# A change to a kernel

A Trainium2 kernel in Tile. Each change is traced through the code before it is run; then its result is given, and at the end why.

## The inputs

From the reference program:

~~~python
D_MODEL = 1024
BATCH = 1
SEQ = 1024
DEPTH = 2
CTX_LEN = 256
GRID_W = 64
N_EVEN = (DEPTH + 1) // 2
N_ODD = DEPTH // 2
A_GROUPS = 4
A_GROUP_DIM = 128
A_WIDTH = A_GROUPS * A_GROUP_DIM
A_CHUNK = 128
B_HEADS = 4
B_HEAD_DIM = 128
B_WIDTH = B_HEADS * B_HEAD_DIM
B_CONV = 3
GDN_CHUNK = 64
AB_SPLITS = (A_WIDTH, 2 * A_WIDTH, 2 * A_WIDTH + 3 * B_WIDTH, 2 * A_WIDTH + 4 * B_WIDTH,
             2 * A_WIDTH + 4 * B_WIDTH + 2 * B_HEADS)
AB_IN = 2 * A_WIDTH + 4 * B_WIDTH + 4 * B_HEADS
AB_MIX = A_WIDTH + B_WIDTH
C_HEADS = 8
C_NOPE = 128
C_ROPE = 64
C_VDIM = 128
C_Q_LORA = 384
C_KV_LORA = 256
C_IN = C_Q_LORA + C_KV_LORA + C_ROPE
Q_BLOCK = 128
ROPE_THETA = 10000.0
D_FF = 2816
FFN_CONV = 3
EPS = 1e-6
kernel_name = 'hybrid_gmlp_gdn_mla_convffn_prefix'
~~~

The reference program's inputs, by name, type and shape:

~~~text
x: float32 [1, 1024, 1024]
c: float32 [1, 1024]
ctx: float32 [1, 256, 1024]
c_ctx: float32 [1024]
ada_w: float32 [2, 1024, 6144]
ada_b: float32 [2, 6144]
norm1_g: float32 [2, 1024]
norm2_g: float32 [2, 1024]
ab_w_in: float32 [1, 1024, 3088]
a_ln_g: float32 [1, 512]
a_ln_b: float32 [1, 512]
a_ws: float32 [1, 4, 128, 128]
a_bs: float32 [1, 4, 128]
b_conv_w: float32 [1, 3, 1536]
b_a_log: float32 [1, 2, 4]
b_dt_bias: float32 [1, 2, 4]
b_norm_g: float32 [1, 128]
ab_w_out: float32 [1, 1024, 1024]
mla_w_in: float32 [1, 1024, 704]
mla_q_norm_g: float32 [1, 384]
mla_kv_norm_g: float32 [1, 256]
mla_w_uq: float32 [1, 384, 1536]
mla_w_ukv: float32 [1, 256, 2048]
mla_w_out: float32 [1, 1024, 1024]
ffn_w_up: float32 [2, 1024, 5632]
ffn_conv_w: float32 [2, 3, 5632]
ffn_w_down: float32 [2, 2816, 1024]
final_g: float32 [1024]
~~~

## The kernel

This version passes the check below. Parts that the changes do not touch are left out, as marked.

~~~python
import math
from contextlib import ExitStack
import concourse.bass as bass
import concourse.tile as tile
from concourse import mybir
F32 = mybir.dt.float32
F32R = mybir.dt.float32r
AF = mybir.ActivationFunctionType
ALU = mybir.AluOpType
AX = mybir.AxisListType
PSUM = bass.MemoryType.PSUM
DRAM = bass.MemoryType.DRAM
P = 128
D = 1024
KD = D // P
SEQ = 1024
CTX = 256
NT = SEQ + CTX
NC = NT // P
# ... lines 20 to 22 left out
NH = 4
CHN = [(0, 256), (256, 512), (768, 512)]
ROUNDS = [[0, 1, 2, 9], [3, 8, 4, 7], [5, 6]]
# ... lines 26 to 28 left out
QLT = 3
KVT = 2
# ... lines 31 to 37 left out
def drain(*gens):
    for g in gens:
        for _ in g:
            pass
def weave(main, fill, n=1, rest=True):
    for _ in main:
        for _ in range(n):
            next(fill, None)
    if rest:
        drain(fill)
# ... lines 48 to 59 left out
        for _ in g:
            yield
class Kern:
    def stream(self, pool, srcs, shape, tag, eng, bufs_raw=2, bufs=2):
        made = {}
        def get(i):
            if i not in made and i < len(srcs):
                made[i] = self.weights(pool, srcs[i], shape, tag, eng, bufs_raw, bufs)
            return made.get(i)
        return get
    def __init__(self, nc, tc, I, out, dbg=None):
        self.nc, self.tc, self.I, self.out, self.dbg = nc, tc, I, out, dbg or {}
# ... lines 72 to 84 left out
    def bank(self, name="b"):
        return self.ps.tile([P, 512], F32, tag="b", name=name)
    def cast(self, eng, dst, src):
        nc = self.nc
        if eng == "act":
            nc.scalar.activation(dst, src, AF.Copy)
        elif eng == "pool":
            nc.gpsimd.tensor_scalar(dst, src, 1.0, 0.0, op0=ALU.mult, op1=ALU.add)
        else:
            nc.vector.tensor_copy(dst, src)
    def split(self, hi, lo, src, eng):
        self.cast(eng, hi, src)
        self.nc.vector.tensor_tensor(lo, src, f(hi), ALU.subtract)
    def mm3(self, ps, ws, xs, first=True, last=True):
# ... lines 99 to 104 left out
    def weights(self, pool, src, shape, tag, eng, bufs_raw=2, bufs=2):
        nc = self.nc
        raw = pool.tile(shape, F32, tag=tag + "r", name=tag + "r", bufs=bufs_raw)
# ... lines 108 to 118 left out
    def rnorm(self, tmp, xs, cn, d, res):
        nc = self.nc
        g = min(4, len(xs))
        ps = self.bank("nsum")
        last = {i % g: i for i in range(len(xs))}
        for i, x in enumerate(xs):
            sq = tmp("sq")[:, :cn]
# ... lines 126 to 141 left out
    def rsqrt(self, r, m, t):
        nc = self.nc
        self.act(t, m, AF.Ln)
        self.act(r, t, AF.Exp, scale=-0.5)
        nc.scalar.activation(t, r, AF.Square)
        nc.vector.scalar_tensor_tensor(out=t, in0=t, scalar=-0.5, in1=m, op0=ALU.mult, op1=ALU.mult)
        nc.vector.scalar_tensor_tensor(out=r, in0=t, scalar=1.5, in1=r, op0=ALU.add, op1=ALU.mult)
    def affine(self, t, k, gs, sh, hi, lo):
        self.nc.scalar.activation(t, t, AF.Identity, scale=gs[:, k:k + 1], bias=sh[:, k:k + 1])
# ... lines 151 to 159 left out
    def ada(self, pool, tag, l, tiles, bufs):
        nc = self.nc
        last, m = None, None
        def finish(u, m):
            ps = self.bank("adat")
            for t in range(4):
                nc.tensor.transpose(ps[:, t * P:(t + 1) * P], m[:, t * P:(t + 1) * P], self.ident)
            md = self.mod[l][:, 4 * u:4 * u + 4, :]
            nc.vector.tensor_reduce(md, ps.rearrange("p (t g r) -> p t r g", t=4, g=4)[:, :, 0:2, :],
                                    axis=AX.X, op=ALU.add)
            nc.vector.tensor_tensor(md, md, bc(self.adab[:, l, 4 * u:4 * u + 4], 2, 2), ALU.add)
# ... lines 171 to 205 left out
    def ffn(self, l, hv, xv, segs, cs, first, g2, G, fill=None, tail=None):
# ... lines 207 to 210 left out
        with ExitStack() as es:
            wp = es.enter_context(tc.tile_pool(name="ffw", bufs=2))
# ... lines 213 to 228 left out
            def up(ci, chunks, pump):
# ... lines 230 to 233 left out
                def group(half, c0, cn):
                    raw, y = raws[half], ys[half]
# ... lines 236 to 264 left out
            def wdown(ci, tag):
                raw = wp.tile([P, D], F32, tag="wur", name="wdr", bufs=3)
# ... lines 267 to 277 left out
            for gi, g in enumerate(groups):
# ... lines 279 to 287 left out
                for ci in g:
                    a = up(ci, first if ci == 0 else cs, pump)
                    if ci == g[-1]:
                        drain(prev)
# ... lines 292 to 296 left out
            if fill is not None:
                drain(fill)
            pend = iter(())
            for c0, cn in cs:
# ... lines 301 to 303 left out
                drain(pend)
                if tail is not None:
                    pend = tail(self.carve(sp, n), c0, cn)
                    next(pend)
            drain(pend)
    def carve(self, sp, n):
        a = sp.tile([P, n], F32, tag="raw", name="ca")
# ... lines 311 to 320 left out
    def conv_taps(self, y, raw, w, segs):
        nc = self.nc
        for s0, sn, _ in segs:
            e = s0 + sn
            nc.vector.scalar_tensor_tensor(out=y[:, s0 + 1:e], in0=raw[:, s0:e - 1], scalar=w[:, 0:1],
                                           in1=y[:, s0 + 1:e], op0=ALU.mult, op1=ALU.add)
            nc.vector.scalar_tensor_tensor(out=y[:, s0:e - 1], in0=raw[:, s0 + 1:e], scalar=w[:, 2:3],
                                           in1=y[:, s0:e - 1], op0=ALU.mult, op1=ALU.add)
    def proj(self, w, hh, hl, c0, cn):
        ps = self.bank("proj")[:, :cn]
# ... lines 331 to 333 left out
    def mixer0(self, l0c, gp):
        nc, tc, I, dr = self.nc, self.tc, self.I, self.dr
# ... lines 336 to 339 left out
        wp = tc.alloc_tile_pool(name="qkvw", bufs=2)
        with tc.tile_pool(name="x0", bufs=1, side="right") as xp:
# ... lines 342 to 344 left out
        get = self.stream(wp, [I["w_t"][ct] for ct in order], [P, KD, P], "wi", "pool", 3)
        kqp = tc.alloc_tile_pool(name="kq", bufs=1, side="right")
        kq = kqp.tile([P, 2, NH, NC, P], F32, name="kq")
        ada = self.ada(wp, "wir", 0, range(16, 48), 3)
        with tc.tile_pool(name="qkvs", bufs=2) as sp:
# ... lines 350 to 367 left out
        with tc.tile_pool(name="gpre", bufs=2) as sp:
            def chunks():
# ... lines 370 to 381 left out
                next(invs[done])
            weave(self.proj_u(get, 12, ug, hh, hl), chunks())
        self.dump("t4", dr["t4"])
        inv = chain(*invs)
        with tc.tile_pool(name="gmv", bufs=2) as sp:
            wv = [sp.tile([P, KD, 512], F32R, name=f"wv{a}", bufs=1) for a in "hl"]
            weave(self.gate(get, 16, range(2), ug, hh, hl), chain(self.spatial_weights(wp, wv), inv), 1, False)
            weave(self.spatial(sp, hh, hl, *wv), inv, 1, False)
        l0c.release()
        self.wo = tc.alloc_tile_pool(name="wo0", bufs=2, side="right")
        self.wo_get = self.stream(self.wo, [I["w_out0"][0, ot] for ot in range(KD)], [P, 4, P], "wo", "pool")
        self.yp = tc.alloc_tile_pool(name="y0", bufs=1, side="right")
        yh = self.yp.tile([P, 4, NT], F32R, name="yah")
        yl = self.yp.tile([P, 4, NT], F32R, name="yal")
        def ya():
            for c0 in range(0, NT, 256):
                t = self.yp.tile([P, 4, 256], F32, tag="yr", name="yr", bufs=2)
                nc.sync.dma_start(t, dr["ya"][:, :, c0:c0 + 256])
                yield
                self.split_y(yh[:, :, c0:c0 + 256], yl[:, :, c0:c0 + 256], t)
# ... lines 402 to 404 left out
        ug.release()
        bp.release()
        wp.release()
# ... lines 408 to 422 stand in the diff
        xs = []
        for c0, cn in CHN:
            x = xp.tile([P, KD, cn], F32, name=f"x0_{c0}")
            nc.sync.dma_start(x, I["x"][:, :, c0:c0 + cn])
            xs.append(x)
        for x, (c0, cn) in zip(xs, CHN):
            res = []
            drain(self.rnorm(tmps, [x[:, k, :] for k in range(KD)], cn, D, res))
            for k in range(KD):
                (nc.gpsimd if k % 3 == 2 else nc.vector).tensor_tensor(x[:, k, :], x[:, k, :], res[0], ALU.mult)
        drain(ada)
        self.consts()
        self.sh1, self.gs1 = self.modv(0, 0), self.gains(0, 1, self.ng[:, 0])
        for x, (c0, cn) in zip(xs, CHN):
            r = 1 if c0 < CTX else 0
            for k in range(KD):
                self.affine(x[:, k, :], k, self.gs1[:, r, :], self.sh1[:, r, :], hh[:, k, c0:c0 + cn],
# ... lines 440 to 446 stand in the diff
                for k in range(KD):
                    q = k % 4
                    nc.tensor.matmul(ps[32 * q:32 * q + 32, :cn], self.wab[:, k, :], f(h[:, k, c0:c0 + cn]),
                                     start=a == 0 and k < 4, stop=a == 1 and k >= 4, tile_position=(0, 32 * q),
                                     skip_group_check=True)
            nc.scalar.copy(abt[:, c0:c0 + cn], ps[:, :cn])
        yield
        ps = self.bank("abt")
        for c in range(NC):
            nc.tensor.matmul(ps[:, c * 16:(c + 1) * 16], abt[:, c * P:(c + 1) * P], self.sel, start=True, stop=True)
        nc.vector.tensor_copy(ab.rearrange("p c r -> p (c r)"), ps[:, :NC * 16])
        yield
    def products(self, get, i, hh, hl, evac):
        for n, (c0, cn) in enumerate(CHN):
            ps = self.proj(get(i), hh, hl, c0, cn)
            if n == 0:
                get(i + 1)
# ... lines 464 to 481 stand in the diff
            get(1)
            raws = [room(), room()]
            for c0, cn in CHN:
                for hd in range(2):
                    self.conv_evac(ct[hd], raws[hd], y[hd])(self.proj(get(hd), hh, hl, c0, cn), c0, cn)
                    yield
            get(2)
            for hd in range(2):
                finish(hd, raws[hd])
        for hd in range(2 if i0 == 0 else 0, NH):
            raw = room()
# ... lines 493 to 499 stand in the diff
            raw, y = [sp.tile([P, NT], F32, tag=t, name=t) for t in ("raw", "y")]
            for i, _ in enumerate(self.products(get, i0 + hd, hh, hl, self.conv_evac(ct, raw, y))):
                if i:
# ... lines 503 to 509 stand in the diff
    def gate(self, get, i0, cts, sp, hh, hl):
        nc = self.nc
        for ct in cts:
            def evac(ps, c0, cn):
                g = sp.tile([P, 512], F32, tag="u", name="gate")[:, :cn]
                self.act(g, ps, AF.Silu)
                nc.gpsimd.tensor_scalar(g, g, self.bng[:, 0:1], 0.0, op0=ALU.mult, op1=ALU.add)
                nc.sync.dma_start(self.dr["sg"][:, ct, c0:c0 + cn], g)
# ... lines 518 to 557 stand in the diff
            ps = self.bank("tt")
            for c in range(cc):
                nc.tensor.transpose(ps[:, c * P:(c + 1) * P], src[:, ci + c, :], self.ident)
            t = pool.tile([P, 4, P], F32, tag="tok", name="tok")[:, :cc, :]
            nc.scalar.copy(t.rearrange("p c i -> p (c i)"), ps[:, :cc * P])
            nc.sync.dma_start(dst[ci:ci + cc, :, hd, :].rearrange("c p d -> p c d"), t)
            yield
    def gates(self, sp, gp, ab):
        nc, tc, I = self.nc, self.tc, self.I
        room = lambda name, shape: sp.tile(shape, F32, name=name, tag=name, bufs=1)
        z = room("z", [P, NC, 8])
        nz = room("nz", [P, NC, 8])
        nc.vector.tensor_tensor(z, ab[:, :, 0:8], bc(self.gpar[:, 1, :], 1, NC), ALU.add)
# ... lines 571 to 575 left out
        nc.vector.tensor_tensor(z, z, nz, ALU.add)
        ea = room("ea", [P, 8])
        self.act(ea, self.gpar[:, 0, :], AF.Exp)
        la = room("la", [P, NC, 8])
        nc.vector.scalar_tensor_tensor(out=la, in0=z, scalar=-1.0, in1=bc(ea, 1, NC), op0=ALU.mult, op1=ALU.mult)
        self.beta = gp.tile([P, NC, 8], F32, name="beta")
# ... lines 582 to 594 left out
        ps = self.bank("cum")
# ... lines 596 to 612 left out
        ps = self.bank("gct")
# ... lines 614 to 617 left out
    def gdn_load(self, sp, c):
# ... lines 619 to 621 left out
        kq = sp.tile([P, 2, NH, P], F32, tag="kqc", name="kqc")
        nc.sync.dma_start(kq, self.dr["t4"][c, :, 0:2])
        return rb, kq
    def gdn_chunk(self, sp, c, rb, kq):
        nc, dr = self.nc, self.dr
        pss = []
        for h2 in range(2):
            ps = self.bank("gs")
            for j in range(2):
                h = 2 * h2 + j
                nc.tensor.matmul(ps[:, j * 256:(j + 1) * 256], kq[:, 0, h, :], kq[:, :, h, :], start=True, stop=True)
            pss.append(ps.rearrange("p (h a i) -> p h a i", h=2, a=2))
        dec = sp.tile([P, 8, P], F32, tag="dec", name="dec")
        na = sp.tile([P, 2, 2, 4, P], F32, tag="na", name="na")
# ... lines 636 to 639 left out
        nc.gpsimd.tensor_tensor(dec[:, 4:], dec[:, 4:], bc(self.mask[1], 1, 4), ALU.add)
        self.act(dec, dec, AF.Exp)
        for d in range(2):
            for h2 in range(2):
                i0 = 4 * d + 2 * h2
                nc.vector.tensor_tensor(na[:, d, 1, 2 * h2:2 * h2 + 2, :], pss[h2][:, :, 1, :], dec[:, i0:i0 + 2, :],
                                        ALU.mult)
            for h in range(4):
                i = 4 * d + h
                nc.vector.scalar_tensor_tensor(out=na[:, d, 0, h, :], in0=pss[h // 2][:, h % 2, 0, :],
                                               scalar=self.beta[:, c, i:i + 1], in1=dec[:, i, :],
                                               op0=ALU.mult, op1=ALU.mult)
        nc.sync.dma_start(dr["na"][c], na)
# ... lines 653 to 667 stand in the diff
        tmp = bp.tile([P, 256 + 16], F32, name="tmp", tag="tmp")
        nc.sync.dma_start(x[:npart], self.I["eye32"][:npart])
        self.cast("pool", nt[:half], nb[:half])
        self.cast("pool", nt[half:npart], nb[half:npart].rearrange("p m c -> p c m"))
        yield
        for j in range(31):
            ni, ncol = 31 - j, j + 1
            t = tmp[:npart, :ni * ncol].rearrange("p (i c) -> p i c", i=ni)
            nc.vector.tensor_tensor(t, bc(nt[:npart, j, j + 1:], 2, ncol), bc(x[:npart, j, :ncol], 1, ni), ALU.mult)
            nc.vector.tensor_tensor(x[:npart, j + 1:, :ncol], x[:npart, j + 1:, :ncol], t, ALU.subtract)
            if j % 4 == 3:
# ... lines 679 to 694 stand in the diff
            def evac(ps, c0, cn):
                u = sp.tile([P, 512], F32, tag="u", name="u")[:, :cn]
                nc.scalar.copy(u, ps)
                nc.sync.dma_start(self.dr["u"][:, ct, c0:c0 + cn], u)
            yield from self.products(get, i0 + ct, hh, hl, evac)
    def spatial(self, sp, hh, hl, wv, wl):
        nc, I, dr = self.nc, self.I, self.dr
        ps = self.bank("lnb")
# ... lines 703 to 706 left out
        nc.vector.tensor_tensor(bias, ps.rearrange("p (g i) -> p g i", g=4), bias, ALU.add)
        def tail(c, v):
# ... lines 709 to 713 left out
            nc.vector.tensor_scalar(rs, mv[:, 1:2], EPS, None, op0=ALU.add)
            nc.gpsimd.tensor_tensor(rs, rs, self.mhalf, ALU.pow)
            nc.vector.tensor_scalar(v, v, mv[:, 0:1], rs, op0=ALU.subtract, op1=ALU.mult)
        def mix(c, v, u):
            ps = self.bank("mix")
# ... lines 719 to 728 left out
        for c in range(NC):
# ... lines 730 to 733 left out
            self.mm3(ps, [(hh[:, k, t0:t0 + P], hl[:, k, t0:t0 + P]) for k in range(KD)],
                     [(wv[:, k, :], wl[:, k, :]) for k in range(KD)])
# ... lines 736 to 745 left out
    def gdn_scan(self, o):
        nc, tc, dr = self.nc, self.tc, self.dr
# ... lines 748 to 750 left out
        for i in range(2):
            e = gp.tile([P, 8, P], F32, name=f"E{i}")
            d1 = gp.tile([P, 4, 64], F32, name=f"D1{i}")
# ... lines 754 to 757 left out
        chunk = lambda d, s: s if d == 0 else ((1 - s) if s < 2 else 11 - s)
        hsl = [slice(0, 4), slice(4, 8)]
        T = {}
# ... lines 761 to 782 stand in the diff
        def prep(s):
            t = T[s]
# ... lines 785 to 790 stand in the diff
            for name, sc in (("ke", self.egc), ("kd", self.ekd)):
                for i in range(8):
                    nc.gpsimd.tensor_scalar(t[name][:, i, :], t4[:, i // 4, 1, i % 4, :], sc[:, cs[i // 4], i:i + 1], 0.0,
                                            op0=ALU.mult, op1=ALU.add)
            yield
            for d in range(2):
                next(mg)
                nc.vector.tensor_tensor(t["qg"][:, hsl[d], :], t["rb"][:, hsl[d], :], t4[:, d, 0], ALU.mult)
                yield
            drain(mg)
            yield
            for d in range(2):
                ps = self.bank("wt")
                for h in range(4):
                    i = 4 * d + h
                    nc.tensor.matmul(ps[:, h * P:(h + 1) * P], t["ke"][:, i, :], t["E"][:, i, :], start=True, stop=True)
                nc.scalar.activation(t["wt"][:, hsl[d], :].rearrange("p h i -> p (h i)"), ps, AF.Copy, scale=-1.0)
            yield
        drain(prep(0))
        S, outs = None, iter(())
        for s in range(NC):
            t = T.pop(s)
            cs, E, t4 = t["cs"], t["E"], t["t4"]
            nxt = prep(s + 1) if s + 1 < NC else iter(())
            vn = sp.tile([P, 8, P], F32, tag="vn", name="vn", bufs=1)
            Sn = sp.tile([P, 8, P], F32, tag="S", name="S")
            for d in range(2):
                ps = self.bank("vn")
                for h in range(4):
                    i = 4 * d + h
                    nc.tensor.matmul(ps[:, h * P:(h + 1) * P], E[:, i, :], t4[:, d, 2, h, :], start=True, stop=s == 0)
                    if s > 0:
                        nc.tensor.matmul(ps[:, h * P:(h + 1) * P], t["wt"][:, i, :], S[:, i, :], start=False, stop=True)
                nc.vector.tensor_tensor(vn[:, hsl[d], :], ps.rearrange("p (h i) -> p h i", h=4),
                                        bc(self.beta[:, cs[d], hsl[d]], 2, P), ALU.mult)
                if d == 0:
                    drain(outs)
                next(nxt, None)
            for d in range(2):
                ps = self.bank("su")
                for h in range(4):
                    i = 4 * d + h
                    hs = slice(h * P, (h + 1) * P)
                    nc.tensor.matmul(ps[:, hs], t["kd"][:, i, :], vn[:, i, :], start=True, stop=True)
                if s == 0:
                    nc.vector.tensor_copy(Sn[:, hsl[d], :].rearrange("p h i -> p (h i)"), ps)
                elif s + 1 < NC:
                    for h in range(4):
                        i = 4 * d + h
# ... lines 840 to 847 stand in the diff
                c = cs[d]
                ps = self.bank("oo")
                for h in range(4):
# ... lines 851 to 855 left out
                if any(chunk(1 - d, q) == c for q in range(s)):
                    nc.vector.tensor_tensor(o[:, :, c, :], pv, o[:, :, c, :], ALU.add)
                    done.append(c)
                else:
                    nc.scalar.activation(o[:, :, c, :], pv, AF.Copy)
                next(nxt, None)
            if s + 2 < NC:
                loads(s + 2)
            outs = self.gdn_out(sp, o, done)
            next(outs, None)
            S = Sn
        yield
        drain(outs)
# ... lines 869 to 871 left out
    def merge(self, sp, t):
        nc = self.nc
        E, D1, d2, nm = t["E"], t["D1"], t["d2"], t["nm"]
        mm = lambda ps, l, r: nc.tensor.matmul(ps, l, r, start=True, stop=True, skip_group_check=True)
        sl = lambda b, n=32: slice(n * b, n * b + n)
        v = lambda ap: ap.rearrange("p (a b) -> p a b", a=4)
        p0 = sp.tile([P, 2, 4, 32], F32, tag="p0", name="p0", bufs=1)
        pairs = [(0, True, 0, 1), (1, True, 3, 2), (0, False, 2, 3), (1, False, 1, 0)]
        for d, full, a, b in pairs:
# ... lines 881 to 887 stand in the diff
        yield
        for d, full, a, b in pairs:
            ps = self.bank("pa")
            A, B, hs = sl(a), sl(b), slice(4 * d, 4 * d + 4)
            for h in range(4):
                pp, ee = p0[B, 1 - full, h, :], E[B, 4 * d + h, B]
                mm(ps[A, sl(h)], pp, ee)
                if full:
                    mm(ps[B, sl(h)], ee, pp)
            nc.vector.tensor_scalar(E[A, hs, B], v(ps[A, :P]), -1.0, None, op0=ALU.mult)
            if full:
                nc.scalar.activation(D1[B, :, sl(a % 2)], v(ps[B, :P]), AF.Copy, scale=-1.0)
        yield
        p1 = sp.tile([P, 4, 64], F32, tag="p1", name="p1", bufs=1)
        for d in range(2):
            A, B = sl(d, 64), sl(1 - d, 64)
            ps = self.bank("pa")
            for h in range(4):
                mm(ps[B, sl(h, 64)], nm[A, d, h, B], D1[A, h, :])
            eng = nc.vector.tensor_copy if d else nc.scalar.copy
            eng(p1[B], v(ps[B, :256]))
        yield
        for d in range(2):
            A, B, hs = sl(d, 64), sl(1 - d, 64), slice(4 * d, 4 * d + 4)
            ps = self.bank("pa")
# ... lines 913 to 918 left out
    def gdn_out(self, sp, o, chunks):
# ... lines 920 to 922 left out
        for c in chunks:
            sq = sp.tile([P, 512], F32, tag="osq", name="osq")
# ... lines 925 to 929 left out
        for c, sq, sg in sqs:
# ... lines 931 to 940 left out
        for ot in range(KD):
# ... lines 942 to 954 left out
    def mla_in(self, hh, hl, ckh, ckl, krh, krl, cqh, cql):
        nc, tc, I = self.nc, self.tc, self.I
        with ExitStack() as es:
            rp = es.enter_context(tc.tile_pool(name="r1", bufs=1))
            wp = es.enter_context(tc.tile_pool(name="w1", bufs=2))
# ... lines 960 to 964 left out
            pend = iter(())
            get(0)
            get(1)
            for c0, cn in CHN:
                for t in range(KVT):
                    nc.scalar.copy(ckr[:, t, c0:c0 + cn], self.proj(get(t), hh, hl, c0, cn))
                drain(pend)
                pend = self.sub_norm(tmps, [ckr[:, t, c0:c0 + cn] for t in range(KVT)], cn, 256, self.kvg,
                                     lambda t, c0=c0, cn=cn: (ckh[:, t, c0:c0 + cn], ckl[:, t, c0:c0 + cn]))
                next(pend)
            for t in range(QLT):
                for i, (c0, cn) in enumerate(LAT):
# ... lines 977 to 979 left out
                    drain(pend)
                    if t == QLT - 1:
                        pend = self.sub_norm(tmps, [cqr[:, k, c0:c0 + cn] for k in range(QLT)], cn, 384, self.qg_,
                                             lambda k, c0=c0, cn=cn: (cqh[:, k, c0:c0 + cn], cql[:, k, c0:c0 + cn]))
                        next(pend)
            for c0, cn in CHN:
                ps = self.proj(get(5), hh, hl, c0, cn)
                drain(pend)
                src = ps
                if c0 >= CTX:
                    src = sp.tile([P, 512], F32, tag="kr", name="kr")
# ... lines 991 to 1010 left out
    def queries(self, cqh, cql):
        nc, tc, I, dr = self.nc, self.tc, self.I, self.dr
        with ExitStack() as es:
            wp = es.enter_context(tc.tile_pool(name="wuq", bufs=2))
# ... lines 1015 to 1017 left out
            for i, t in enumerate(order):
                wh, wl = get(i)
                for c0, cn in LAT:
# ... lines 1021 to 1027 left out
                    src = ps
                    if t >= 8:
                        src = sp.tile([P, 512], F32, tag="qr", name="qr", bufs=1)
# ... lines 1031 to 1042 left out
    def attention(self, ckh, ckl, krh, krl, o, fq, release):
        nc, tc, I, dr = self.nc, self.tc, self.I, self.dr
        NK = NT // P
        NQ = SEQ // P
        wp = tc.alloc_tile_pool(name="wat", bufs=1, side="right")
        kp = tc.alloc_tile_pool(name="kat", bufs=2, side="right")
        hd = {}
# ... lines 1050 to 1086 left out
        sp = tc.alloc_tile_pool(name="sat", bufs=2, side="right")
# ... lines 1088 to 1129 left out
        for h in range(AH):
            nxt = iter(())
            if h + 1 < AH:
                qs_[h + 1] = query(h + 1)
                nxt = prep(h + 1)
# ... lines 1135 to 1147 left out
            drain(nxt)
# ... lines 1149 to 1153 left out
    def out1(self, o, xa, g1, hA, gs2, sh2):
        nc, tc, I = self.nc, self.tc, self.I
        with ExitStack() as es:
            yp = es.enter_context(tc.tile_pool(name="y1", bufs=1))
            wp = es.enter_context(tc.tile_pool(name="wo1", bufs=2))
            np_ = es.enter_context(tc.tile_pool(name="n2", bufs=1))
            yh = yp.tile([P, KD, SEQ], F32R, name="oh")
            yl = yp.tile([P, KD, SEQ], F32R, name="ol")
            get = self.stream(wp, [I["w_out1"][ot] for ot in range(KD)] * 2, [P, KD, P], "wi", "pool")
            get(0)
            pend = iter(())
# ... lines 1165 to 1168 left out
            for c0, cn in LAT:
# ... lines 1170 to 1178 left out
                if c0 == 0:
                    pend = self.mod_h(self.temps(np_, nsq=2, nr=1, nt=1), [xa[:, k, :cn] for k in range(KD)], cn,
                                      gs2[:, 0, :], sh2[:, 0, :], lambda k: (hA[0][:, k, :], hA[1][:, k, :]))
            drain(pend)
    def run(self):
        nc, tc, I = self.nc, self.tc, self.I
        with ExitStack() as es:
            self.ps = es.enter_context(tc.tile_pool(name="ps", bufs=8, space=PSUM))
            self.dp = es.enter_context(tc.tile_pool(name="dram", bufs=1, space=DRAM))
            cp = self.cp = es.enter_context(tc.tile_pool(name="const", bufs=1))
            l0c = tc.alloc_tile_pool(name="l0c", bufs=1, side="right")
            def const(name, shape, pool=cp, src=None):
                t = pool.tile(shape, F32, name=name + "_c")
                nc.sync.dma_start(t, I[name] if src is None else src)
                return t
            cc = const("cc", [P, KD, 2])
            self.cst = cp.tile([P, KD, 32], F32, name="cst32")
            nc.vector.memset(self.cst, 0.0)
            self.act(self.cst[:, :, 0:2], cc, AF.Silu)
            cst = const("cst", [P, 2, P], src=I["cst"][:, 0:2])
            self.ident, self.ones = cst[:, 0, :], cst[:, 1, :]
            self.mhalf = cp.tile([P, 1], F32, name="mhalf")
            nc.vector.memset(self.mhalf, -0.5)
            self.adab = const("ada_b", [P, 2, 48])
            self.ng = ng = const("norm_g", [P, 5, KD])
# ... lines 1204 to 1210 stand in the diff
            cst2 = l0c.tile([P, 5, P], F32, name="cst2")
            self.tri = [cst2[:, 0, :], cst2[:, 1, :]]
            self.mask = [cst2[:, 2, :], cst2[:, 3, :]]
            self.sel = cst2[:, 4, :16]
            self.wab = l0c.tile([P, KD, 32], F32, name="wab")
            self.bconv = l0c.tile([P, 12, 3], F32, name="bconv")
# ... lines 1217 to 1225 left out
            def consts():
                for t, src in ((self.bconv, I["b_conv"]), (self.bng, I["b_norm_g"]), (cst2, I["cst"][:, 2:7]),
                               (self.wab, I["w_ab"]), (self.gpar, I["gpar"].partition_broadcast(P)),
                               (self.fconv, I["f_conv"]), (self.kvg, I["kv_g"]), (self.qg_, I["q_g"]),
                               (self.wst, I["a_ws"]), (self.bsb, I["a_bs"].partition_broadcast(P)),
                               (self.lng, I["a_ln_g"]), (self.lnb, I["a_ln_b"].partition_broadcast(P))):
                    nc.sync.dma_start(t, src)
            self.consts = consts
            cseg, lseg = (0, CTX, 1), (CTX, SEQ, 0)
# ... lines 1235 to 1237 left out
            xa = xap.tile([P, KD, NT], F32, name="xa")
            op = tc.alloc_tile_pool(name="yb", bufs=1)
            o = op.tile([P, NH, NC, P], F32, name="o")
            yb = o.rearrange("p h c i -> p h (c i)")
            scan = self.gdn_scan(o)
            def loads():
# ... lines 1244 to 1249 stand in the diff
            weave(self.out0(self.wo_get, [(c0, yah[:, :, c0:c0 + cn], yal[:, :, c0:c0 + cn]) for c0, cn in CHN], xa, g1), ld)
            self.yp.release()
            self.wo.release()
            def half1(pool):
                def get(c0, cn):
                    yh = pool.tile([P, 4, cn], F32R, name=f"ybh{c0}", tag=f"ybh{cn}", bufs=512 // cn)
                    yl = pool.tile([P, 4, cn], F32R, name=f"ybl{c0}", tag=f"ybl{cn}", bufs=512 // cn)
# ... lines 1257 to 1268 stand in the diff
                drain(self.out0(get, [y], xa, g1))
                drain(scan)
            self.dump("yb", yb)
            CHB = [(0, 256), (512, 512), (256, 256), (1024, 256)]
            hp = tc.alloc_tile_pool(name="h", bufs=1, side="right")
            hh = hp.tile([P, KD, NT], F32R, name="hh1")
            hl = hp.tile([P, KD, NT], F32R, name="hl1")
            hv = lambda k, c0, cn: (hh[:, k, c0:c0 + cn], hl[:, k, c0:c0 + cn])
            xv = lambda k, c0, cn: xa[:, k, c0:c0 + cn]
            def norm(tmp, c0, cn, gs, sh):
                r = 1 if c0 < CTX else 0
                return self.mod_h(tmp, [xv(k, c0, cn) for k in range(KD)], cn, gs[:, r, :], sh[:, r, :],
                                  lambda k: hv(k, c0, cn))
            with ExitStack() as es2:
                yp = es2.enter_context(tc.tile_pool(name="y0b", bufs=1))
# ... lines 1284 to 1290 stand in the diff
            op.release()
            self.dump("x0", xa[:, :, CTX:])
            self.dump("c0", xa[:, :, :CTX])
            m1 = {}
            def ada1():
                yield from self.ada(self.ffw, "wur", 1, range(48), 3)
                m1.update(sh1=self.modv(1, 0), gs1=self.gains(1, 1, ng[:, 2]), g1=self.modv(1, 2), sh2=self.modv(1, 3),
                          gs2=self.gains(1, 4, ng[:, 3]), g2=self.modv(1, 5))
            def tail0(tmp, c0, cn):
                yield from norm(tmp, c0, cn, m1["gs1"], m1["sh1"])
                if c0 >= CTX:
                    nc.sync.dma_start(dr["xt"][:, :, c0 - CTX:c0 - CTX + cn], xa[:, :, c0:c0 + cn])
            self.ffn(0, hv, xv, [cseg, lseg], CHN, CHB, g2, 1, ada1(), tail0)
            self.dump("x1", xa[:, :, CTX:])
            self.dump("c1", xa[:, :, :CTX])
# ... lines 1306 to 1308 left out
            ckh = ckp.tile([P, KVT, NT], F32R, name="ckh")
            ckl = ckp.tile([P, KVT, NT], F32R, name="ckl")
            krh = ckp.tile([P, NT], F32R, name="krh")
            krl = ckp.tile([P, NT], F32R, name="krl")
            cqp = tc.alloc_tile_pool(name="cq", bufs=1)
            cqh = cqp.tile([P, QLT, SEQ], F32R, name="cqh")
            cql = cqp.tile([P, QLT, SEQ], F32R, name="cql")
# ... lines 1316 to 1334 left out
            with tc.tile_pool(name="n3", bufs=1) as np_:
                drain(self.mod_h(self.temps(np_), [xa[:, k, 512:] for k in range(KD)], 512, gs2[:, 0, :], sh2[:, 0, :],
# ... lines 1337 to 1364 left out
    o["w_t"] = _tiles(np, np.concatenate([w[:, 1024:3072], w[:, :1024]], axis=1), KD)
# ... lines 1366 to 1376 left out
    o["w_out0"] = np.stack([_tiles(np, i["ab_w_out"][0][h * 512:(h + 1) * 512], 4) for h in range(2)])
# ... lines 1378 to 1419 left out
~~~

## The check

Each version is built for the chip and then run in the instruction-level simulator with its race detector on. The run must end, and the outputs must be finite and agree with the reference within bounds. A version can fail by a data race, a semaphore race, a deadlock, NaN or inf, wrong values, a read of memory that it has not written, or a refusal by the build. The simulator fills memory that was never written with NaN and refuses most reads of bytes that still belong to an earlier tile. Tile gives a tile its slot at its first write; tiles of one tag take their slots in the order in which the code first writes them, while other ready work may be reordered; a deadlock over slots is found when the kernel is built.

## Change 1, to the kernel above

~~~diff
--- before.py
+++ after.py
@@ -408,15 +408,6 @@
         hp.release()
         self.dump("ya", dr["ya"])
         return yh, yl
-    def split_y(self, yh, yl, src):
-        for k in range(4):
-            self.split(yh[:, k, :], yl[:, k, :], src[:, k, :], "act")
-    def spatial_weights(self, wp, wv):
-        for t in range(4):
-            raw = wp.tile([P, KD, P], F32, tag="wir", name="wvr", bufs=3)
-            self.nc.sync.dma_start(raw, self.I["w_t"][20 + t])
-            self.split(wv[0][:, :, t * P:(t + 1) * P], wv[1][:, :, t * P:(t + 1) * P], raw, "act")
-            yield
     def norm0(self, xp, hh, hl, ada):
         nc, I = self.nc, self.I
         tmps = self.temps(xp)
@@ -440,7 +431,7 @@
                             hl[:, k, c0:c0 + cn])
     def alphabeta(self, sp, hh, hl, ab):
         nc = self.nc
-        abt = sp.tile([P, NT], F32, tag="abt", name="abt", bufs=1)
+        abt = sp.tile([P, NT], F32, tag="sq", name="abt", bufs=1)
         for c0, cn in CHN:
             ps = self.bank("ab")
             for a, h in enumerate((hh, hl)):
@@ -464,18 +455,17 @@
             evac(ps, c0, cn)
             yield
     def conv_evac(self, ct, raw, y):
-        def evac(ps, c0, cn):
-            self.nc.scalar.activation(raw[:, c0:c0 + cn], ps, AF.Copy)
-            self.nc.scalar.activation(y[:, c0:c0 + cn], ps, AF.Copy, scale=self.bconv[:, ct, 1:2])
-        return evac
+        return lambda ps, c0, cn: self.nc.scalar.copy(raw[:, c0:c0 + cn], ps)
+    def conv_centre(self, ct, raw, y):
+        self.nc.gpsimd.tensor_scalar(y, raw, self.bconv[:, ct, 1:2], 0.0, op0=ALU.mult, op1=ALU.add)
+        self.conv_taps(y, raw, self.bconv[:, ct, :], [(0, CTX, 1), (CTX, SEQ, 0)])
     def qk(self, get, i0, sp, hh, hl, kq):
-        segs = [(0, CTX, 1), (CTX, SEQ, 0)]
         typ = 1 if i0 == 0 else 0
         y = [kq[:, 1 - typ, hd].rearrange("p c i -> p (c i)") for hd in range(NH)]
         ct = [NH * typ + hd for hd in range(NH)]
         room = lambda: sp.tile([P, NT], F32, tag="raw", name="raw")
         def finish(hd, raw):
-            self.conv_taps(y[hd], raw, self.bconv[:, ct[hd], :], segs)
+            self.conv_centre(ct[hd], raw, y[hd])
             self.act(y[hd], y[hd], AF.Silu)
         if i0 == 0:
             get(0)
@@ -493,7 +483,6 @@
             yield from self.products(get, i0 + hd, hh, hl, self.conv_evac(ct[hd], raw, y[hd]))
             finish(hd, raw)
     def vtiles(self, get, i0, sp, hh, hl):
-        segs = [(0, CTX, 1), (CTX, SEQ, 0)]
         tok = iter(())
         for hd in range(NH):
             ct = 2 * NH + hd
@@ -503,7 +492,7 @@
                     next(tok, None)
                 yield
             drain(tok)
-            self.conv_taps(y, raw, self.bconv[:, ct, :], segs)
+            self.conv_centre(ct, raw, y)
             self.act(y, y, AF.Silu)
             tok = self.to_tok(sp, y.rearrange("p (c i) -> p c i", c=NC), self.dr["t4"][:, :, 3], hd)
         drain(tok)
@@ -518,40 +507,46 @@
             yield from self.products(get, i0 + ct, hh, hl, evac)
     def l2norm(self, sp, kq, typ):
         nc, dr = self.nc, self.dr
-        def finish(hd, ci, cc, sq):
-            n = cc * P
-            src = kq[:, 1 - typ, hd, ci:ci + cc, :].rearrange("p c i -> p (c i)")
-            ps = self.bank("l2")[:, :n]
-            nc.tensor.matmul(ps, self.ones, sq, start=True, stop=True)
-            m = sp.tile([P, 512], F32, tag="l2m", name="l2m", bufs=1)[:, :n]
-            r = sp.tile([P, 512], F32, tag="l2r", name="l2r", bufs=1)[:, :n]
+        def length(hd):
+            src = kq[:, 1 - typ, hd].rearrange("p c i -> p (c i)")
+            sq = sp.tile([P, NT], F32, tag="sq", name="sq", bufs=1)
+            nc.scalar.activation(sq, src, AF.Square)
+            yield
+            ps = self.bank("l2")[:, :NC]
+            for c in range(NC):
+                nc.tensor.matmul(ps[:, c:c + 1], sq[:, c * P:(c + 1) * P], self.ones[:, :1], start=True, stop=True)
+            m, r, t = [sp.tile([P, NC], F32, tag="l2" + a, name="l2" + a) for a in "mrt"]
             sc = float(P) if typ == 0 else 1.0
             nc.vector.tensor_scalar(m, ps, sc, EPS * sc, op0=ALU.mult, op1=ALU.add)
-            self.rsqrt(r, m, sq)
-            nc.gpsimd.tensor_tensor(src, src, r, ALU.mult)
-            if ci == 8:
-                nc.sync.dma_start(dr["t4"][:, :, 1 - typ, hd, :].rearrange("c p i -> p c i"), kq[:, 1 - typ, hd])
-        pend, tok = None, iter(())
-        for hd in range(NH):
-            for ci, cc in ((0, 4), (4, 4), (8, 2)):
-                sq = sp.tile([P, 512], F32, tag="sq", name="sq")[:, :cc * P]
-                src = kq[:, 1 - typ, hd, ci:ci + cc, :].rearrange("p c i -> p (c i)")
-                nc.scalar.activation(sq, src, AF.Square)
+            self.rsqrt(r, m, t)
+            yield
+            pend = None
+            for ci, cc in ((0, 4), (4, 4), (8, 2), (None, 0)):
                 if pend is not None:
-                    finish(*pend)
-                    if ci > 0:
-                        next(tok, None)
-                    if pend[1] == 8 and typ == 1:
-                        drain(tok)
-                        tok = self.to_tok(sp, kq[:, 0, pend[0]], dr["t4"][:, :, 2], pend[0])
-                pend = (hd, ci, cc, sq)
+                    p0, pc, dg = pend
+                    ps = self.bank("l2r")[:, :pc * P]
+                    nc.tensor.matmul(ps, self.ones, dg[:, :pc * P], start=True, stop=True)
+                    x = kq[:, 1 - typ, hd, p0:p0 + pc, :].rearrange("p c i -> p (c i)")
+                    nc.vector.tensor_tensor(x, x, ps, ALU.mult)
+                if cc:
+                    dg = sp.tile([P, 4 * P], F32, tag="dg", name="dg")
+                    for c in range(cc):
+                        nc.gpsimd.tensor_scalar(dg[:, c * P:(c + 1) * P], self.ident, r[:, ci + c:ci + c + 1], 0.0,
+                                                op0=ALU.mult, op1=ALU.add)
+                    pend = (ci, cc, dg)
+                    yield
+            nc.sync.dma_start(dr["t4"][:, :, 1 - typ, hd, :].rearrange("c p i -> p c i"), kq[:, 1 - typ, hd])
+            if typ == 1:
                 yield
-        finish(*pend)
-        drain(tok)
-        if typ == 1:
-            yield
-            yield
-            yield from self.to_tok(sp, kq[:, 0, NH - 1], dr["t4"][:, :, 2], NH - 1)
+                yield from self.to_tok(sp, kq[:, 0, hd], dr["t4"][:, :, 2], hd)
+        gs = [length(hd) for hd in range(NH)]
+        n = 6 if typ == 0 else 10
+        lag = 3
+        for i in range(n + lag * (NH - 1)):
+            for hd in range(NH):
+                if 0 <= i - lag * hd:
+                    next(gs[hd], None)
+            yield
     def to_tok(self, pool, src, dst, hd):
         nc = self.nc
         for ci, cc in ((0, 4), (4, 4), (8, 2)):
@@ -653,15 +648,17 @@
     def gdn_inv(self, bp, r):
         nc, dr = self.nc, self.dr
         chunks = ROUNDS[r]
-        half = 16 * len(chunks)
+        nb4 = 4 * len(chunks)
+        half = NH * nb4
         npart = 2 * half
         nb = bp.tile([P, 32, 32], F32, name=f"nb{r}")
         for d in range(2):
             for i, c in enumerate(chunks):
-                for b in range(4):
-                    p0 = d * half + i * 16 + b * 4
-                    bs = slice(32 * b, 32 * b + 32)
-                    nc.sync.dma_start(nb[p0:p0 + 4], dr["na"][c, bs, d, 0, :, bs].rearrange("j n i -> n j i"))
+                for n in range(NH):
+                    p0 = d * half + n * nb4 + 4 * i
+                    src = dr["na"][c, :, d, 0, n]
+                    src = bass.AP(tensor=src.tensor, offset=src.offset, ap=[[32 * src.ap[0][0] + 32, 4], [src.ap[0][0], 32], [1, 32]])
+                    nc.sync.dma_start(nb[p0:p0 + 4], src)
         yield
         nt = bp.tile([P, 32, 32], F32, name="nt", tag="nt")
         x = bp.tile([P, 32, 32], F32, name="xb", tag="xb")
@@ -679,16 +676,26 @@
                 yield
         self.cast("pool", nb[:npart], x[:npart].rearrange("p m c -> p c m"))
         for d in range(2):
-            sl = slice(d * half, d * half + half)
-            nc.sync.dma_start(dr["dinv"][r, sl], (x if d == 0 else nb)[sl])
-            nc.sync.dma_start(dr["einv"][r, sl], (nb if d == 0 else x)[sl])
+            for name, src in (("dinv", (x, nb)[d]), ("einv", (nb, x)[d])):
+                for n in range(NH):
+                    p0 = d * half + n * nb4
+                    nc.sync.dma_start(dr[name][r, d, :nb4, :, n, :], src[p0:p0 + nb4])
         yield
     @staticmethod
-    def block(t, c, d, b):
+    def block(t, c, d):
         for r, rd in enumerate(ROUNDS):
             if c in rd:
-                p0 = d * 16 * len(rd) + rd.index(c) * 16 + b * 4
-                return t[r, p0:p0 + 4].rearrange("n m c -> m n c")
+                i = 4 * rd.index(c)
+                return t[r, d, i:i + 4].rearrange("b m n c -> (b m) n c")
+    def split_y(self, yh, yl, src):
+        for k in range(4):
+            self.split(yh[:, k, :], yl[:, k, :], src[:, k, :], "act")
+    def spatial_weights(self, wp, wv):
+        for t in range(4):
+            raw = wp.tile([P, KD, P], F32, tag="wir", name="wvr", bufs=3)
+            self.nc.sync.dma_start(raw, self.I["w_t"][20 + t])
+            self.split(wv[0][:, :, t * P:(t + 1) * P], wv[1][:, :, t * P:(t + 1) * P], raw, "act")
+            yield
     def proj_u(self, get, i0, sp, hh, hl):
         nc = self.nc
         for ct in range(4):
@@ -761,22 +768,18 @@
         def loads(s):
             t = T[s] = dict(E=Es[s % 2], D1=D1s[s % 2], cs=[chunk(0, s), chunk(1, s)])
             for name, shape in (("nm", [P, 2, 4, P]), ("at", [P, 2, 4, P]), ("t4", [P, 2, 3, 4, P]), ("rb", [P, 8, P]),
-                                ("d2", [P, 4, 32])):
+                                ("ei", [P, 8, 32]), ("d2", [P, 2, 4, 32])):
                 t[name] = lp.tile(shape, F32, tag=name, name=name)
             for d in range(2):
                 c = t["cs"][d]
-                for b in range(4):
-                    bs = slice(32 * b, 32 * b + 32)
-                    nc.sync.dma_start(t["E"][bs, hsl[d], bs], self.block(dr["einv"], c, d, b))
-                    if b // 2 == d:
-                        nc.sync.dma_start(t["D1"][bs, :, 32 * (b % 2):32 * (b % 2) + 32], self.block(dr["dinv"], c, d, b))
-                b = 2 - d
-                nc.sync.dma_start(t["d2"][32 * b:32 * b + 32], self.block(dr["dinv"], c, d, b))
+                nc.sync.dma_start(t["ei"][:, hsl[d]], self.block(dr["einv"], c, d))
+                nc.sync.dma_start(t["d2"][:, d], self.block(dr["dinv"], c, d))
                 nc.sync.dma_start(t["nm"][:, d], dr["na"][c, :, d, 0])
                 nc.sync.dma_start(t["t4"][:, d], dr["t4"][c, :, 1:4])
                 nc.sync.dma_start(t["rb"][:, hsl[d], :], self.gcd[c * 8 + 4 * d:c * 8 + 4 * d + 4, :].partition_broadcast(P))
                 nc.sync.dma_start(t["at"][:, d], dr["na"][c, :, d, 1])
         loads(0)
+        yield
         loads(1)
         yield
         sp = tc.alloc_tile_pool(name="scan", bufs=2)
@@ -785,6 +788,13 @@
             cs, t4 = t["cs"], t["t4"]
             for name, b in (("ke", 1), ("kd", 2), ("qg", 2), ("wt", 1)):
                 t[name] = sp.tile([P, 8, P], F32, tag=name, name=name, bufs=b)
+            for d in range(2):
+                for b in range(4):
+                    bs = slice(32 * b, 32 * b + 32)
+                    self.cast("pool", t["E"][bs, hsl[d], bs], t["ei"][bs, hsl[d]])
+                    if b // 2 == d:
+                        nc.scalar.copy(t["D1"][bs, :, 32 * (b % 2):32 * (b % 2) + 32], t["d2"][bs, d])
+            yield
             mg = self.merge(sp, t)
             next(mg)
             self.act(t["rb"], t["rb"], AF.Exp)
@@ -840,8 +850,10 @@
                         nc.vector.scalar_tensor_tensor(out=Sn[:, i, :], in0=S[:, i, :],
                                                        scalar=self.ge[:, cs[d], i:i + 1], in1=ps[:, h * P:(h + 1) * P],
                                                        op0=ALU.mult, op1=ALU.add)
-                if s + 2 == NC:
-                    yield
+                if d == 0:
+                    next(nxt, None)
+            if s + 2 == NC:
+                yield
             next(nxt, None)
             done = []
             for d in range(2):
@@ -881,7 +893,7 @@
             ps = self.bank("pa")
             A, B = sl(a), sl(b)
             for h in range(4):
-                dd = D1[A, h, sl(a % 2)] if full else d2[A, h, :]
+                dd = D1[A, h, sl(a % 2)] if full else d2[A, d, h, :]
                 mm(ps[B, sl(h)], nm[A, d, h, B], dd)
             eng = nc.vector.tensor_copy if full else nc.scalar.copy
             eng(p0[B, 1 - full], v(ps[B, :P]))
@@ -1204,7 +1216,7 @@
             self.mod = [cp.tile([P, 48, 2], F32, name=f"mod{l}") for l in range(2)]
             dt = lambda name, shape: self.dp.tile(shape, F32, name=name)
             dr = self.dr = dict(t4=dt("t4", [NC, P, 4, NH, P]), na=dt("na", [NC, P, 2, 2, 4, P]),
-                                dinv=dt("dinv", [len(ROUNDS), P, 32, 32]), einv=dt("einv", [len(ROUNDS), P, 32, 32]),
+                                dinv=dt("dinv", [len(ROUNDS), 2, 16, 32, NH, 32]), einv=dt("einv", [len(ROUNDS), 2, 16, 32, NH, 32]),
                                 sg=dt("sg", [P, 4, NT]), u=dt("u", [P, 4, NT]), ya=dt("ya", [P, 4, NT]),
                                 xt=dt("xtd", [P, KD, SEQ]), qn=dt("qn", [AH, P, 2, SEQ]), qr=dt("qrd", [AH, P, SEQ]))
             self.gcd = dt("gcd", [NC * 8, P])
@@ -1244,6 +1256,11 @@
                 for c0, cn in CHN:
                     nc.sync.dma_start(xa[:, :, c0:c0 + cn], I["x"][:, :, c0:c0 + cn])
                     yield
+                for _ in range(6):
+                    yield
+                next(scan)
+                for _ in range(6):
+                    yield
                 next(scan)
             ld = loads()
             next(ld)
@@ -1257,12 +1274,13 @@
                     self.split_y(yh, yl, yb[:, :, c0:c0 + cn])
                     return c0, yh, yl
                 return get
-            wout = lambda pool: self.stream(pool, [I["w_out0"][1, ot] for ot in range(KD)] * 2, [P, 4, P], "wo", "pool")
+            wout = lambda pool, raw: self.stream(pool, [I["w_out0"][1, ot] for ot in range(KD)] * 2, [P, 4, P], "wo", "pool",
+                                                 raw)
             next(scan)
             with ExitStack() as es2:
                 yp = es2.enter_context(tc.tile_pool(name="y0a", bufs=1, side="right"))
                 wp = es2.enter_context(tc.tile_pool(name="wo0a", bufs=2, side="right"))
-                get = wout(wp)
+                get = wout(wp, 1)
                 get(0)
                 y = half1(yp)(0, CTX)
                 next(scan)
@@ -1284,7 +1302,7 @@
                 wp = es2.enter_context(tc.tile_pool(name="wo0b", bufs=2))
                 np_ = es2.enter_context(tc.tile_pool(name="n0b", bufs=1))
                 tmps = self.temps(np_, nsq=3, nr=1, nt=2)
-                get, y = wout(wp), half1(yp)
+                get, y = wout(wp, 2), half1(yp)
                 weave(self.out0(get, [y(512, 512)], xa, g1), norm(tmps, 0, CTX, gs2, sh2))
                 weave(self.out0(lambda i: get(KD + i), [y(256, 256), y(1024, 256)], xa, g1), norm(tmps, 512, 512, gs2, sh2))
                 drain(norm(tmps, 256, 256, gs2, sh2), norm(tmps, 1024, 256, gs2, sh2))
~~~

### Trace

1. The diff in order.
 - `split_y` and `spatial_weights` move to a later place with the same bodies.
 - `alphabeta`: `abt` takes tag "sq".
 - `conv_evac` only copies to `raw`; the new `conv_centre` makes y on gpsimd, then the taps. `qk` and `vtiles` call it.
 - `l2norm` is rewritten: per-head generators, tags sq, l2m/l2r/l2t, dg, banks "l2" and "l2r".
 - `gdn_inv` and `block`: new partition order, a hand-built access pattern, DRAM shapes of `dinv`/`einv`.
 - `gdn_scan`: new tile "ei", larger "d2", block copies moved into `prep`, yields moved.
 - `merge`: `d2[A, d, h, :]`.
 - `run`: extra yields in `loads`, `wout` takes a raw count.

2. Convolution. Who writes y before the taps? `nc.gpsimd.tensor_scalar(y, raw, self.bconv[:, ct, 1:2], 0.0, ...)` covers all 1280 columns, and raw is filled by the three CHN copies (0..256, 256..768, 768..1280). Both operands are SBUF, so gpsimd is legal, and the PSUM read stays on ScalarE. In `vtiles`, `drain(tok)` precedes `conv_centre`, so the older y has already been traced to its last reader. The taps are unchanged. The values match the old centre term.

3. `l2norm` arithmetic. For each c, `matmul(ps[:, c:c+1], sq[:, c*P:(c+1)*P], self.ones[:, :1])` gives token j on partition j the sum over 128 channels: [128,10] after ten matmuls. Each has start=True on one bank; by the Trainium skill's PSUM page that clears bits and not data, and nothing accumulates, so earlier columns survive. m, r, t are [128,10], all written before read in `rsqrt`. `dg` block c is ident scaled by r per partition; ones.T @ dg yields r[j] in column j on every partition. `tensor_tensor(x, x, ps, MULT)` on VectorE has one PSUM input. The broadcast equals the old r.

4. `l2norm` steps. For one head: step 0 sq, 1 sums and rsqrt, 2 dg0, 3 mm0 and dg1, 4 mm1 and dg2, 5 mm2 (256 columns, exactly those written) and the store. Typ 0 ends in six calls; typ 1 yields at 5, then `to_tok` yields at 6, 7, 8, and call 9 ends: ten. Head hd gets n+9-3·hd calls, at least n. Nothing is cut off.

5. Does a one-buffer or two-buffer tag lock there? Head hd writes sq at i=3hd and reads it at 3hd+1; the next write is at 3hd+3. r lives 3hd+1..3hd+4, and head hd+2 writes at 3hd+7. For dg, at i=3hd+5 the inner loop runs head hd first (consuming dg2), then head hd+1 writes. Every reuse follows its reader in code order.

6. `abt` and `sq` share a slot if they share a pool, both [P,NT], bufs=1. `abt` is read by the ten `self.sel` matmuls after its yield. A cycle would need a head's "l2" bank to be written between `alphabeta`'s first yield and its matmuls. The calls that would interleave them are in the left-out lines 350 to 367, so this is not decided by print; nothing printed interleaves them.

7. `gdn_inv` load. `dr["na"][c, :, d, 0, n]` has row stride 2·2·4·128=2048. The pattern [[65568,4],[2048,32],[1,32]] addresses na row 32b+j, column 32b+i: diagonal block b. The furthest offset, 3·65568+31·2048+31, is row 127, column 127. The destination is `nb[p0:p0+4]` with p0 = d·half+n·nb4+4i. With four chunks nb4=16, half=64, npart=128; with two, 8, 32, 64. For n=3, i=3, d=1: 64+48+12=124..127, inside. All npart rows are written once. The partition step stays in dim 0 on the SBUF side. The elimination is per partition, and d still divides at `half`, so a permutation inside a half is harmless.

8. `gdn_inv` store. `dr[name][r, d, :nb4, :, n, :]` is [nb4,32,32], matching `src[p0:p0+nb4]`. (x, nb)[d] for dinv and (nb, x)[d] for einv repeat the old choices. `block` takes t[r, d, i:i+4] with i=4·index and groups "(b m)": strides b 4096, m 128, and 32·128=4096, so it merges to [128,4,32]. Round 2 has two chunks: rows 0..7 are written and i is 0 or 4, so no unwritten DRAM is read.

9. `loads` and `prep`. `ei[:, hsl[d]]` and `d2[:, d]` are fully written for both d. `cast("pool", E[bs, hsl[d], bs], ei[bs, hsl[d]])` moves [32,4,32] on the same partitions. D1 is written for b//2==d, the old set. `merge` with (0,False,2,3) reads partitions 64..95 at d=0, and (1,False,1,0) reads 32..63 at d=1: the old blocks b=2-d. Could E be overwritten while in use? prep(s+1) writes Es[(s+1)%2], last read in step s-1 and traced earlier, so the write waits for it.

10. Count of `prep` yields: one after the casts, one after ke/kd, two for qg, one after `drain(mg)`, one after wt, six in all. Per step s the nexts are two in vn, one at d==0 in su, one after, two in oo: six. Old was five and five. So wt(s+1) is written before the next step replaces `nxt`. kd and qg have two buffers; wt's single buffer is written after the vn reads of step s.

11. Scan resumes. Old: one next inside `loads`, one before `with`, one inside, then the drain. New yields: after loads(0), after loads(1), one at s=8, one after the loop. `loads` in `run` now nexts twice, with six yields before each, and weave's default rest=True drains it even if out0 is short. The next before `with` reaches s=8; the inner next runs s=8's rest and s=9. `half1(yp)(0, CTX)` reads chunks 0 and 1, finished at s=1 and drained in s=2. Pools "scan" and after are still allocated after `self.wo.release()`, as before.

12. Space. ei adds 1024 bytes and d2 grows by 512; with two buffers that is 3072, and `wout(wp, 1)` returns 2048 in the y0a phase, net about 1 KiB. The l2norm pool shrinks: abt, two sq, l2m, l2r held 13312; now 5120+4096 plus small tiles. The total cannot be formed from the printed lines. raw=1 still works: each raw is consumed by its own split.

13. Weighing. The riskiest new access is the hand-built diagonal read of `na`, closed by the stride arithmetic in step 7. The prep count closes in step 10. What stays open is the shared "sq" slot and the unseen space total, neither shown to fail. The forecast is a pass.

Verdict before the run: it passes the check (chance of passing: 82 in 100).

### Result

The version passed the check.

## Why change 1 passed

A near version produced NaN or inf:

~~~text
NonfiniteError: t4_81 has 16384 nan elements, 12.5%
~~~

From that version to this one:

~~~diff
--- before.py
+++ after.py
@@ -541,5 +541,5 @@
                 yield from self.to_tok(sp, kq[:, 0, hd], dr["t4"][:, :, 2], hd)
         gs = [length(hd) for hd in range(NH)]
-        n = 5 if typ == 0 else 9
+        n = 6 if typ == 0 else 10
         lag = 3
         for i in range(n + lag * (NH - 1)):
~~~

The near version differs only in the call budget of the staggered `length` generators. `n = 6 if typ == 0 else 10` with `range(n + lag * (NH - 1))` gives head hd n+9−3·hd calls, so head 3 gets exactly n, and nothing drains a generator left unfinished.

For typ 0, calls 1 to 5 end at the yields after `sq`, after `rsqrt` and after the three `dg` builds. Only call 6 does the last multiply, for chunks 8 and 9, and the `nc.sync.dma_start(dr["t4"]...)`. With 5, head 3 stops before its store, so `dr["t4"][:, :, 1, 3, :]` is never written; heads 0 to 2 still get 14, 11 and 8 calls. For typ 1, nine calls already finish all stores and the tenth only returns, so the typ 0 number does the work.

The message fits. `gdn_load` reads `dr["t4"][c, :, 0:2]`, 128·2·4·128 = 131072 elements. One head of one kind is 128·128 = 16384, which is 12.5%. That `t4_81` names this read is likely; the message does not name the instruction. The deciding rule, one `next` per step with no final drain, comes from the code.

On a chip. No chip run of this version is shown, and a pass in the simulator leaves that open.

The trace in hindsight. The cause is reached by step 4, which counts n+9−3·hd calls per head and "Typ 0 ends in six calls". That count is what the near version violates, by one call for head 3 alone.

Step 6 rested on left-out lines for the interleaving of `abt` and `sq`, and step 12 on a space total that the print does not give. The pass settles both for the build and the simulator: no slot cycle was found and the pools fit. Step 13 ranked the diagonal read of `na` as riskiest; it closes by step 7's arithmetic, and the pass agrees.

To carry over. When a change advances generators by a fixed number of `next` calls with a stagger and no final drain, count the calls the last one receives against the calls needed to reach its final store.
